# A change to a kernel

A Trainium2 kernel in Tile. Each change is traced through the code before it is run; then its result is given, and at the end why.

## The inputs

From the reference program:

~~~python
D_MODEL = 2048
BATCH = 1
SEQ = 256
DEPTH = 2
N_A = DEPTH // 2
N_B = DEPTH - N_A
POOL_WINDOWS = (2, 4, 8, 16)
N_POOL_GROUPS = len(POOL_WINDOWS)
POOL_GROUP_DIM = D_MODEL // N_POOL_GROUPS
QK_NOPE_DIM = 128
QK_ROPE_DIM = 64
V_HEAD_DIM = 128
N_HEADS = D_MODEL // V_HEAD_DIM
KV_LORA_RANK = D_MODEL // 4
Q_LORA_RANK = ((1536 * D_MODEL // 7168 + 127) // 128) * 128
Q_HEAD_DIM = QK_NOPE_DIM + QK_ROPE_DIM
SM_SCALE = Q_HEAD_DIM ** -0.5
ROPE_THETA = 10000.0
Q_BLOCK = 128
FFN_DIM = ((8 * D_MODEL // 3 + 255) // 256) * 256
N_MOD = 6
EPS = 1e-6
kernel_name = "yoco_pool_mla_adaln_trunk"
_drawn_inputs = setup_inputs
def setup_inputs(seed: int = 0) -> dict:
    key = jax.random.key(seed)
    ks = jax.random.split(key, 32)
    f32 = jnp.float32
    def nrm(k, shape, std):
        return jax.random.normal(k, shape, f32) * std
    def gain(k, shape):
        return 1.0 + 0.02 * jax.random.normal(k, shape, f32)
    D, F, H = D_MODEL, FFN_DIM, N_HEADS
    positions = (jax.random.randint(ks[2], (BATCH, 1), 0, 1024, dtype=jnp.int32)
                 + jnp.arange(SEQ, dtype=jnp.int32)[None, :])
    return {
        "x": nrm(ks[0], (BATCH, SEQ, D), 1.0),
        "c": nrm(ks[1], (BATCH, D), 1.0),
        "positions": positions,
        "mod_w": nrm(ks[3], (DEPTH, D, N_MOD * D), 0.5 * D ** -0.5),
        "mod_b": nrm(ks[4], (DEPTH, N_MOD * D), 0.02),
        "norm_mix": gain(ks[5], (DEPTH, D)),
        "norm_ffn": gain(ks[6], (DEPTH, D)),
        "pool_w": nrm(ks[7], (N_A, N_POOL_GROUPS, POOL_GROUP_DIM, POOL_GROUP_DIM), POOL_GROUP_DIM ** -0.5),
        "pool_scale": gain(ks[8], (N_A, D)),
        "kv_mod_w": nrm(ks[9], (D, 2 * D), 0.5 * D ** -0.5),
        "kv_mod_b": nrm(ks[10], (2 * D,), 0.02),
        "kv_in_norm": gain(ks[11], (D,)),
        "w_dkv": nrm(ks[12], (D, KV_LORA_RANK), D ** -0.5),
        "kv_norm": gain(ks[13], (KV_LORA_RANK,)),
        "w_uk": nrm(ks[14], (KV_LORA_RANK, H * QK_NOPE_DIM), KV_LORA_RANK ** -0.5),
        "w_uv": nrm(ks[15], (KV_LORA_RANK, H * V_HEAD_DIM), KV_LORA_RANK ** -0.5),
        "w_kr": nrm(ks[16], (D, QK_ROPE_DIM), D ** -0.5),
        "w_dq": nrm(ks[17], (N_B, D, Q_LORA_RANK), D ** -0.5),
        "q_norm": gain(ks[18], (N_B, Q_LORA_RANK)),
        "w_uq": nrm(ks[19], (N_B, Q_LORA_RANK, H * Q_HEAD_DIM), Q_LORA_RANK ** -0.5),
        "w_o": nrm(ks[20], (N_B, H * V_HEAD_DIM, D), (H * V_HEAD_DIM) ** -0.5),
        "ffn_gate": nrm(ks[21], (DEPTH, D, F), D ** -0.5),
        "ffn_up": nrm(ks[22], (DEPTH, D, F), D ** -0.5),
        "ffn_down": nrm(ks[23], (DEPTH, F, D), F ** -0.5),
        "final_norm": gain(ks[24], (D,)),
    }
def setup_inputs(seed=0):
    import zlib
    import numpy as np
    out = dict(_drawn_inputs(seed))
    spreads = {}
    factors = {'norm_mix': 8.0,
     'norm_ffn': 6.677,
     'pool_scale': 8.0,
     'kv_mod_b': 8.0,
     'kv_in_norm': 26.648,
     'kv_norm': 33.003,
     'q_norm': 26.88,
     'final_norm': 8.107}
    for name, (base, spread) in spreads.items():
        noise = np.random.default_rng([zlib.crc32(name.encode()), seed]).standard_normal(out[name].shape)
        drawn = base * np.exp(spread * noise) if base else spread * noise
        out[name] = __import__('jax').numpy.asarray(drawn.astype(out[name].dtype))
    for name, factor in factors.items():
        out[name] = (out[name] * factor).astype(out[name].dtype)
    return out
~~~

## The kernel

This version passes the check below.

~~~python
from contextlib import ExitStack, nullcontext
import numpy as np
import concourse.bass as bass
import concourse.tile as tile
from concourse import mybir
from concourse._compat import with_exitstack
F32 = mybir.dt.float32
F32R = mybir.dt.float32r
I32 = mybir.dt.int32
AF = mybir.ActivationFunctionType
ALU = mybir.AluOpType
AX = mybir.AxisListType
P = 128
T = 256
NT = T // P
D = 2048
KD = D // P
CH = 512
ND = D // CH
F = 5632
NF = F // CH
H = 16
NOPE = 128
ROPE = 64
HALF = ROPE // 2
QH = NOPE + ROPE
LORA = 512
KL = LORA // P
SCALE = QH ** -0.5
EPS = 1e-6
WINDOWS = (2, 4, 8, 16)
NEG = -1e30
MAGIC = 12582912.0
C_ID = 0
C_MASK = C_ID + P
C_SWAP = C_MASK + P
C_FREQ = C_SWAP + P
C_SIGN = C_FREQ + 1
C_END = C_SIGN + 1
BAND_W = T + P
FFN_STEPS = "p0 p1 t0 p2 t1 p3 t2 p4 p5 d0 t3 t4 p6 t5 d1 p7 t6 p8 t7 p9 t8 d2 p10 t9 t10 d3".split()
BEGUN = 5
GM_PE = (3, 8, KD - 2, KD - 1)
G0_UNITS, G1_UNITS = 18, 18
LATE, MLA_LATE, WO_LATE = 2, 10, 8
V_C, V_NM, V_NF, V_KVIN, V_KVN, V_QN, V_END = 0, 16, 48, 80, 96, 100, 104
def shape_constants():
    con = np.zeros((P, C_END), np.float32)
    con[:, C_ID:C_ID + P] = np.eye(P, dtype=np.float32)
    q = np.arange(P)
    con[:, C_MASK:C_MASK + P] = np.where(q[None, :] <= q[:, None], 0.0, NEG)
    con[q, C_SWAP + (q ^ HALF)] = 1.0
    freq = (10000.0 ** (-np.arange(0, ROPE, 2, dtype=np.float64) / ROPE)).astype(np.float32)
    con[:, C_FREQ] = freq[q % HALF]
    con[:, C_SIGN] = np.where(q % ROPE < HALF, -1.0, 1.0)
    band = np.zeros((P, len(WINDOWS), BAND_W), np.float32)
    t = np.arange(T)
    for g, w in enumerate(WINDOWS):
        lag = t[None, :] - t[:, None]
        cnt = np.minimum(t + 1, w).astype(np.float32)
        full = np.where((lag >= 0) & (lag < w), np.float32(1.0) / cnt[None, :], np.float32(0.0))
        full = (full - np.eye(T, dtype=np.float32)).astype(np.float32)
        band[:, g, :T] = full[:P]
        band[:, g, T:] = full[P:, P:]
    return con, band.reshape(P, -1)
@with_exitstack
def tile_trunk(ctx: ExitStack, tc: tile.TileContext, a: dict, out: bass.AP):
    nc = tc.nc
    sync, act, dve, pe, pool = nc.sync, nc.scalar, nc.vector, nc.tensor, nc.gpsimd
    const = ctx.enter_context(tc.tile_pool(name="const", bufs=1))
    work = ctx.enter_context(tc.tile_pool(name="work", bufs=1))
    psum = ctx.enter_context(tc.tile_pool(name="psum", bufs=8, space=bass.MemoryType.PSUM))
    n_names = [0]
    def nm(s):
        n_names[0] += 1
        return f"{s}_{n_names[0]}"
    def raw_t(shape, dt=F32):
        return work.tile(shape, dt, tag="raw", bufs=6, name=nm("raw"))
    def hl_t(shape, dt=F32R):
        return work.tile(shape, dt, tag="hl", bufs=6, name=nm("hl"))
    def act_t(shape, dt=F32R):
        return work.tile(shape, dt, tag="act", bufs=8, name=nm("act"))
    def t2k(shape, dt=F32):
        return work.tile(shape, dt, tag="t2k", bufs=7, name=nm("t2k"))
    def small(shape, dt=F32, bufs=4):
        return work.tile(shape, dt, tag="sm", bufs=bufs, name=nm("sm"))
    def ps_t():
        return psum.tile([P, CH], F32, tag="ps", name=nm("ps"))
    con = const.tile([P, C_END], F32, name="con")
    sync.dma_start(con, a["con"])
    ident = con[:, C_ID:C_ID + P]
    mask = con[:, C_MASK:C_MASK + P]
    swap = con[:, C_SWAP:C_SWAP + P]
    ones = const.tile([P, P], F32, name="ones")
    pool.memset(ones, 1.0)
    mhalf = const.tile([P, NT], F32, name="mhalf")
    pool.memset(mhalf, -0.5)
    vrows = t2k([V_END, P])
    sync.dma_start(vrows[V_C:V_C + 16], a["c"].rearrange("b (r q) -> (b r) q", q=P))
    sync.dma_start(vrows[V_NM:V_NM + 32], a["norm_mix"].rearrange("l (r q) -> (l r) q", q=P))
    sync.dma_start(vrows[V_NF:V_NF + 32], a["norm_ffn"].rearrange("l (r q) -> (l r) q", q=P))
    sync.dma_start(vrows[V_KVIN:V_KVIN + 16], a["kv_in_norm"].rearrange("(r q) -> r q", q=P))
    sync.dma_start(vrows[V_KVN:V_KVN + 4], a["kv_norm"].rearrange("(r q) -> r q", q=P))
    sync.dma_start(vrows[V_QN:V_QN + 4], a["q_norm"].rearrange("l (r q) -> (l r) q", q=P))
    vps = ps_t()
    pe.transpose(vps[:, :V_END], vrows, ident[:V_END, :V_END])
    vcol = const.tile([P, V_END], F32, name="vcol")
    dve.tensor_copy(vcol, vps[:, :V_END])
    s_col = const.tile([P, KD], F32, name="s_col")
    act.activation(s_col, vcol[:, V_C:V_C + KD], AF.Silu)
    x = const.tile([P, NT, D], F32, name="x")
    cols = const.tile([P, 10, KD], F32, name="cols")
    class Part:
        def __init__(self, w, b, done):
            self.w, self.b, self.done, self.kt = w, b, done, 0
        def unit(self):
            if self.kt == 0:
                self.acc = work.tile([P, D], F32, tag="acc", bufs=2, name=nm("acc"))
                pool.memset(self.acc, 0.0)
                sync.dma_start(self.acc[0:1, :], self.b)
            r = raw_t([P, D])
            sync.dma_start(r, self.w[self.kt * P:(self.kt + 1) * P, :])
            self.add(r)
            self.kt += 1
            if self.kt == KD:
                self.done(self.acc)
        def add(self, r):
            dve.scalar_tensor_tensor(out=self.acc, in0=r, scalar=s_col[:, self.kt:self.kt + 1],
                                     in1=self.acc, op0=ALU.mult, op1=ALU.add)
    class SharedPart(Part):
        def add(self, r):
            if self.kt == 0:
                self.banks = [ps_t() for _ in range(ND)]
            if self.kt not in GM_PE:
                super().add(r)
                return
            if self.kt == KD - 2:
                for j in range(ND):
                    pe.matmul(self.banks[j], lhsT=ones, rhs=self.acc[:, j * CH:(j + 1) * CH], start=False, stop=False)
            rep = t2k([P, P])
            act.activation(rep, ones, AF.Copy, scale=s_col[:, self.kt:self.kt + 1])
            for j in range(ND):
                pe.matmul(self.banks[j], lhsT=rep, rhs=r[:, j * CH:(j + 1) * CH], start=self.kt == GM_PE[0],
                          stop=self.kt == KD - 1)
    class BlockPart:
        def __init__(self, w, b, col, done, shared):
            self.w, self.b, self.col, self.done, self.shared, self.kt = w, b, col, done, shared, 0
            self.banks = None
        def unit(self):
            pick = slice(self.col, self.col + CH)
            if self.kt == 0:
                self.acc = work.tile([P, 2, CH], F32, tag="acc", bufs=2, name=nm("acc"))
                pool.memset(self.acc, 0.0)
                sync.dma_start(self.acc[0:1], self.b.rearrange("o (i n) -> o i n", i=2)[:, :, pick])
                if self.shared:
                    self.banks = [ps_t() for _ in range(2)]
            r = raw_t([P, 2, 2, CH])
            rows = self.w[self.kt * P:(self.kt + 2) * P, :].rearrange("(k p) (i n) -> p k i n", p=P, i=2)
            for k in range(2):
                sync.dma_start(r[:, k], rows[:, k, :, pick])
            for k in range(2):
                s_ = s_col[:, self.kt + k:self.kt + k + 1]
                if self.shared and k == 1:
                    for i in range(2):
                        pe.matmul(self.banks[i][0:1, :], lhsT=s_, rhs=r[:, k, i, :], start=self.kt == 0,
                                  stop=self.kt == KD - 2)
                else:
                    dve.scalar_tensor_tensor(out=self.acc, in0=r[:, k], scalar=s_, in1=self.acc,
                                             op0=ALU.mult, op1=ALU.add)
            self.kt += 2
            if self.kt == KD:
                self.done(self.acc, self.banks)
    def to_cols(fin):
        def done(acc):
            pt = ps_t()
            for j in range(KD):
                pe.matmul(pt[:, j:j + 1], lhsT=acc[:, j * P:(j + 1) * P], rhs=ones[:, 0:1], start=True, stop=True)
            fin(pt[:, :KD])
        return done
    def shift_to(i):
        return to_cols(lambda pt: dve.tensor_copy(cols[:, i, :], pt))
    def scale_to(i, g):
        return to_cols(lambda pt: dve.scalar_tensor_tensor(
            out=cols[:, i, :], in0=pt, scalar=1.0, in1=vcol[:, g:g + KD], op0=ALU.add, op1=ALU.mult))
    gates = {}
    def gate_to(name):
        def done(acc):
            g = work.tile([P, D], F32, tag="gate", bufs=1, name=nm("gate"))
            for j in range(ND):
                pt = ps_t()
                js = slice(j * CH, (j + 1) * CH)
                pe.matmul(pt, lhsT=ones, rhs=acc[:, js], start=True, stop=True)
                act.activation(g[:, js], pt, AF.Copy)
            gates[name] = g
        return done
    def mod_part(l, i, done):
        cs = slice(i * D, (i + 1) * D)
        return Part(a["mod_w"][l][:, cs], a["mod_b"][l:l + 1, cs], done)
    def kv_part(i, done):
        cs = slice(i * D, (i + 1) * D)
        return Part(a["kv_mod_w"][:, cs], a["kv_mod_b"][None, cs], done)
    C_SM0, C_AM0, C_SF0, C_AF0, C_SKV, C_AKV, C_SM1, C_AM1, C_SF1, C_AF1 = range(10)
    background = []
    def push(part, units=KD):
        background.extend([part] * units)
    def pump(n):
        for _ in range(min(n, len(background))):
            background.pop(0).unit()
    rate, credit, goal = [0.0], [0.0], [10 ** 6]
    def tick():
        credit[0] += rate[0]
        while credit[0] >= 1.0:
            credit[0] -= 1.0
            if len(background) > goal[0]:
                pump(1)
    def plan(left, units):
        pump(len(background) - goal[0])
        goal[0], credit[0] = left, 0.0
        rate[0] = (len(background) - left) / units if units else 0.0
    def split(r, shape):
        tick()
        hi, lo = hl_t(shape), hl_t(shape)
        with tc.high_priority(offset=100):
            act.activation(hi, r, AF.Copy)
        with tc.high_priority(offset=100):
            dve.tensor_tensor(out=lo, in0=r, in1=hi.bitcast(F32), op=ALU.subtract)
        return hi, lo
    early = {}
    def w_unit(src):
        if repr(src) in early:
            return early.pop(repr(src))
        shape = [P, KL, src.shape[1]]
        r = raw_t(shape)
        sync.dma_start(r, src.rearrange("(k p) n -> p k n", p=P))
        return split(r, shape)
    def w_early(src):
        early[repr(src)] = w_unit(src)
    def mm3(dst, sh, sl, wh, wl, first, last):
        pe.matmul(dst, lhsT=sh, rhs=wl, start=first, stop=False)
        pe.matmul(dst, lhsT=sh, rhs=wh, start=False, stop=False)
        pe.matmul(dst, lhsT=sl, rhs=wh, start=False, stop=last)
    def proj_unit(banks, t_, hi, lo, first, last):
        order = [(k, tok) for k in range(KL) for tok in range(NT)]
        if last:
            order.sort(key=lambda o: o[1])
        for k, tok in order:
            ts_ = slice(tok * P, (tok + 1) * P)
            mm3(banks[tok], t_[:, 0, k, ts_], t_[:, 1, k, ts_], hi[:, k, :], lo[:, k, :],
                first and k == 0, last and k == KL - 1)
    def proj(src, tiles):
        banks = [ps_t() for _ in range(NT)]
        for u in range(len(tiles)):
            hi, lo = w_unit(src[u * CH:(u + 1) * CH, :])
            proj_unit(banks, tiles[u], hi, lo, u == 0, u == len(tiles) - 1)
        return banks
    ssq = [None]
    def stat_start():
        ssq[0] = work.tile([P, NT, ND], F32, tag="ssq", bufs=2, name=nm("ssq"))
    def stat_piece(tok, j):
        junk = work.tile([P, CH], mybir.dt.bfloat16, tag="junk", bufs=1, name=nm("junk"))
        act.activation(junk, x[:, tok, j * CH:(j + 1) * CH], AF.Square, accum_out=ssq[0][:, tok, j:j + 1])
    def rsqrt_mean(dst, ss, n):
        v = small([P, NT])
        dve.tensor_scalar(out=v, in0=ss, scalar1=1.0 / n, scalar2=EPS, op0=ALU.mult, op1=ALU.add)
        pool.tensor_tensor(out=dst, in0=v, in1=mhalf, op=ALU.pow)
    def stat_finish():
        with tc.high_priority(offset=2000):
            ss = small([P, NT])
            dve.tensor_reduce(out=ss, in_=ssq[0], axis=AX.X, op=ALU.add)
            rstd = work.tile([P, NT], F32, tag="rstd", bufs=2, name=nm("rstd"))
            rsqrt_mean(rstd, ss, D)
        return rstd
    def scaled(rstd, j):
        pieces = []
        for tok in range(NT):
            xr = t2k([P, CH])
            dve.tensor_scalar(out=xr, in0=x[:, tok, j * CH:(j + 1) * CH], scalar1=rstd[:, tok:tok + 1], scalar2=None,
                              op0=ALU.mult)
            pieces.append(xr)
        return pieces
    def diagonals(rstd):
        dg = t2k([P, NT, P])
        for tok in range(NT):
          with urgent():
            dve.tensor_scalar(out=dg[:, tok, :], in0=ident, scalar1=rstd[:, tok:tok + 1], scalar2=None, op0=ALU.mult)
        return dg
    def modulated(dg, j, targets):
        with urgent() if j == 0 else nullcontext():
            return modulated_(dg, j, targets)
    def modulated_(dg, j, targets):
        tiles = [act_t([P, 2, KL, T]) for _ in targets]
        for h2 in range(2):
            pt = ps_t().rearrange("p (k t) -> p k t", k=2)
            for kk in range(2):
                for tok in range(NT):
                    d0 = j * CH + (2 * h2 + kk) * P
                    pe.matmul(pt[:, kk, tok * P:(tok + 1) * P], lhsT=x[:, tok, d0:d0 + P], rhs=dg[:, tok, :],
                              start=True, stop=True)
            for (ca, cb), t_ in zip(targets, tiles):
                for kk in range(2):
                    k = 2 * h2 + kk
                    scale, bias = (cols[:, i, j * KL + k:j * KL + k + 1] for i in (ca, cb))
                    full = t2k([P, T])
                    act.activation(full, pt[:, kk, :], AF.Identity, scale=scale, bias=bias)
                    act.activation(t_[:, 0, k, :], full, AF.Copy)
                    dve.tensor_tensor(out=t_[:, 1, k, :], in0=full, in1=t_[:, 0, k, :].bitcast(F32), op=ALU.subtract)
        return tiles
    def urgent():
        return tc.high_priority(offset=2000)
    def add_gated(bank, g, tok, j, stat):
        with urgent() if stat else nullcontext():
            add_gated_(bank, g, tok, j, stat)
    def add_gated_(bank, g, tok, j, stat):
        js = slice(j * CH, (j + 1) * CH)
        t_ = t2k([P, CH])
        dve.tensor_tensor(out=t_, in0=bank, in1=g[:, js], op=ALU.mult)
        dve.tensor_tensor(out=x[:, tok, js], in0=x[:, tok, js], in1=t_, op=ALU.add)
        if stat:
            stat_piece(tok, j)
    GATE, UP = range(2)
    def ffn_weights(l):
        return a["ffn_gate"][l], a["ffn_up"][l], a["ffn_down"][l]
    class Begun:
        def __init__(self, w, c, held):
            self.w, self.c, self.held, self.part = w[:, c * CH:(c + 1) * CH], c, held, None
        def block(self, j, t_):
            if not self.held or j == 0:
                self.banks = [ps_t() for _ in range(NT)]
            hi, lo = w_unit(self.w[j * CH:(j + 1) * CH, :])
            ends = not self.held
            proj_unit(self.banks, t_, hi, lo, ends or j == 0, ends or j == ND - 1)
            if not self.held:
                for tok in range(NT):
                    if j == 0:
                        act.activation(self.part[:, tok, :], self.banks[tok], AF.Copy)
                    else:
                        dve.tensor_tensor(out=self.part[:, tok, :], in0=self.banks[tok], in1=self.part[:, tok, :],
                                          op=ALU.add)
        def result(self):
            return [self.banks[tok] if self.held else self.part[:, tok, :] for tok in range(NT)]
    def begin(l, chunks, held):
        begun = {}
        for c in chunks:
            begun[c] = [Begun(w, c, c in held) for w in ffn_weights(l)[:2]]
            if c not in held:
                both = act_t([P, 2, NT, CH], F32)
                for i in range(2):
                    begun[c][i].part = both[:, i]
        return begun
    def ffn(l, hT, gate_name, begun, after_gate, then, last_piece=None):
        wd = ffn_weights(l)[2]
        mids, nat, groups = {}, {}, [[0, 1, 2], [3, 4, 5], [6, 7, 8], [9, 10]]
        group_end = {g[-1]: g for g in groups}
        def project(c, which):
            if c in begun:
                begun[c][which].block(ND - 1, hT[ND - 1])
                return begun[c][which].result()
            return proj(ffn_weights(l)[which][:, c * CH:(c + 1) * CH], hT)
        def transposed(c):
            m = act_t([P, 2, KL, T])
            for tok in range(NT):
                pt = ps_t()
                for f in range(KL):
                    pe.transpose(pt[:, f * P:(f + 1) * P], nat[c][tok][:, f * P:(f + 1) * P], ident)
                v = pt.rearrange("p (f t) -> p f t", f=KL)
                ts_ = slice(tok * P, (tok + 1) * P)
                act.activation(m[:, 0, :, ts_], v, AF.Copy)
                dve.tensor_tensor(out=m[:, 1, :, ts_], in0=v, in1=m[:, 0, :, ts_].bitcast(F32), op=ALU.subtract)
            mids[c] = m
        def down(i):
            g = groups[i]
            if i == 0:
                plan(*after_gate)
            last = g[-1] == NF - 1
            if last:
                stat_start()
            for j in range(ND):
                js = slice(j * CH, (j + 1) * CH)
                banks = [ps_t() for _ in range(NT)]
                for c in g:
                    hi, lo = w_unit(wd[c * CH:(c + 1) * CH, js])
                    proj_unit(banks, mids[c], hi, lo, c == g[0], c == g[-1])
                if last and j == ND - 1:
                    then()
                for tok in range(NT):
                    add_gated(banks[tok], gates[gate_name], tok, j, last)
                    if last and last_piece:
                        last_piece(tok, j)
        def project_chunk(c):
            gb = project(c, GATE)
            nat[c] = []
            for tok in range(NT):
                sg = t2k([P, CH])
                act.activation(sg, gb[tok], AF.Silu)
                nat[c].append(sg)
            ub = project(c, UP)
            for tok in range(NT):
                dve.tensor_tensor(out=nat[c][tok], in0=ub[tok], in1=nat[c][tok], op=ALU.mult)
        for step in FFN_STEPS:
            {"p": project_chunk, "t": transposed, "d": down}[step[0]](int(step[1:]))
        return stat_finish()
    cos_t = const.tile([P, T], F32, name="cos_t")
    sin_t = const.tile([P, T], F32, name="sin_t")
    def rope_tables():
        pos_i = t2k([P, T], I32)
        sync.dma_start(pos_i, a["positions"][0:1, :].to_broadcast([P, T]))
        ang = t2k([P, T])
        dve.tensor_copy(ang, pos_i)
        dve.tensor_scalar(out=ang, in0=ang, scalar1=con[:, C_FREQ:C_FREQ + 1], scalar2=None, op0=ALU.mult)
        two_pi = 2.0 * np.pi
        parts, rest = [], two_pi
        for bits in (4, 11, 19):
            c_ = float(np.floor(rest * 2.0 ** bits) / 2.0 ** bits)
            parts.append(c_)
            rest -= c_
        parts.append(float(rest))
        kk = t2k([P, T])
        for unit in (65536.0, 1.0):
            dve.tensor_scalar(out=kk, in0=ang, scalar1=1.0 / (two_pi * unit), scalar2=MAGIC, op0=ALU.mult, op1=ALU.add)
            dve.tensor_scalar(out=kk, in0=kk, scalar1=MAGIC, scalar2=None, op0=ALU.subtract)
            for c_ in parts:
                dve.scalar_tensor_tensor(out=ang, in0=kk, scalar=-c_ * unit, in1=ang, op0=ALU.mult, op1=ALU.add)
        angc = t2k([P, T])
        dve.tensor_scalar(out=angc, in0=ang, scalar1=float(np.pi / 2), scalar2=None, op0=ALU.add)
        dve.tensor_scalar(out=kk, in0=angc, scalar1=float(np.pi), scalar2=-two_pi, op0=ALU.is_gt, op1=ALU.mult)
        dve.tensor_tensor(out=angc, in0=angc, in1=kk, op=ALU.add)
        for t_ in (ang, angc):
            dve.tensor_scalar(out=t_, in0=t_, scalar1=3.1415925, scalar2=-3.1415925, op0=ALU.min, op1=ALU.max)
        act.activation(cos_t, angc, AF.Sin)
        act.activation(sin_t, ang, AF.Sin)
        dve.tensor_scalar(out=sin_t, in0=sin_t, scalar1=con[:, C_SIGN:C_SIGN + 1], scalar2=None, op0=ALU.mult)
    def rope_start(bank):
        t_ = t2k([P, 2, T])
        act.activation(t_[:, 0, :], bank, AF.Copy)
        return t_
    def rope_end(t_, dsts):
        pt = ps_t()
        pe.matmul(pt[:, :T], lhsT=swap, rhs=t_[:, 0, :], start=True, stop=True)
        dve.tensor_tensor(out=t_[:, 1, :], in0=pt[:, :T], in1=sin_t, op=ALU.mult)
        dve.tensor_tensor(out=t_[:, 0, :], in0=t_[:, 0, :], in1=cos_t, op=ALU.mult)
        for rows, dst in dsts:
            dve.tensor_tensor(out=dst, in0=t_[rows, 0, :], in1=t_[rows, 1, :], op=ALU.add)
    for tok in range(NT):
        sync.dma_start(x[:, tok, :], a["x"][0, tok * P:(tok + 1) * P, :])
    band = hl_t([P, len(WINDOWS), BAND_W], F32)
    sync.dma_start(band, a["band"].rearrange("p (g n) -> p g n", g=len(WINDOWS)))
    psc = hl_t([P, D], F32)
    stat_start()
    for tok in range(NT):
        for j in range(ND):
            stat_piece(tok, j)
    rstd = stat_finish()
    push(mod_part(0, 0, shift_to(C_SM0)))
    push(mod_part(0, 1, scale_to(C_AM0, V_NM)))
    pump(KD)
    flat = hl_t([P, len(WINDOWS), T], F32)
    pooled = [act_t([P, 2, KL, T], F32) for _ in range(2)]
    for g in range(ND):
        pieces = scaled(rstd, g)
        pt = ps_t()
        pe.matmul(pt[:, :T], lhsT=ones, rhs=band[:, g, :T], start=True, stop=False)
        pe.matmul(pt[:, P:T], lhsT=ones, rhs=band[:, g, T:], start=False, stop=True)
        act.activation(flat[:, g, :], pt[:, :T], AF.Copy)
        for h2 in range(2):
            pt = ps_t().rearrange("p (k t) -> p k t", k=2)
            for i in range(2):
                ks = slice((2 * h2 + i) * P, (2 * h2 + i + 1) * P)
                pe.matmul(pt[:, i, :], lhsT=pieces[0][:, ks], rhs=band[:, g, :T], start=True, stop=False)
                pe.matmul(pt[:, i, P:T], lhsT=pieces[1][:, ks], rhs=band[:, g, T:], start=False, stop=True)
            act.activation(pooled[g // 2][:, g % 2, 2 * h2:2 * h2 + 2, :], pt, AF.Copy)
    rope_tables()
    pump(KD)
    wp = []
    for g in range(ND):
        wp.append(act_t([P, KL, CH], F32))
        sync.dma_start(wp[g], a["pool_w"][0, g].rearrange("(k p) n -> p k n", p=P))
    ps_row = t2k([P, CH])
    for j in range(ND):
        sync.dma_start(ps_row[j * 32:j * 32 + 1, :], a["pool_scale"][0:1, j * CH:(j + 1) * CH])
    for j in range(ND):
        pt = ps_t()
        pe.matmul(pt, lhsT=ones[j * 32:j * 32 + 1, :], rhs=ps_row[j * 32:j * 32 + 1, :], start=True, stop=True)
        act.activation(psc[:, j * CH:(j + 1) * CH], pt, AF.Copy)
    cs = slice(2 * D, 3 * D)
    gm = SharedPart(a["mod_w"][0][:, cs], a["mod_b"][0:1, cs], None)
    def gm_done(acc):
        g = work.tile([P, D], F32, tag="gate", bufs=1, name=nm("gate"))
        for j in range(ND):
            js = slice(j * CH, (j + 1) * CH)
            dve.tensor_tensor(out=g[:, js], in0=gm.banks[j], in1=psc[:, js], op=ALU.mult)
        gates["pool"] = g
    gm.done = gm_done
    push(gm)
    y = [act_t([P, D], F32) for _ in range(NT)]
    for g in range(ND):
        d_ = pooled[g // 2][:, g % 2]
        for k in range(KL):
            kt = g * KL + k
            sh = t2k([P, T])
            act.activation(sh, flat[:, g, :], AF.Copy, scale=cols[:, C_SM0, kt:kt + 1])
            dve.scalar_tensor_tensor(out=d_[:, k, :], in0=d_[:, k, :], scalar=cols[:, C_AM0, kt:kt + 1], in1=sh,
                                     op0=ALU.mult, op1=ALU.add)
        for tok in range(NT):
            pt = ps_t()
            for k in range(KL):
                pe.matmul(pt, lhsT=d_[:, k, tok * P:(tok + 1) * P], rhs=wp[g][:, k, :], start=k == 0, stop=k == KL - 1)
            act.activation(y[tok][:, g * CH:(g + 1) * CH], pt, AF.Copy)
        pump(KD // ND)
    stat_start()
    for g in range(ND):
        for tok in range(NT):
            add_gated(y[tok][:, g * CH:(g + 1) * CH], gates["pool"], tok, g, True)
    rstd = stat_finish()
    def sf_block(l, j, cshift, cscale, shared=False):
        def done(acc, banks):
            pt = ps_t()
            rows = []
            if banks:
                for bank in banks:
                    rows.append(t2k([P, CH]))
                    act.activation(rows[-1][0:1, :], bank[0:1, :], AF.Copy)
            for i in range(2):
                for k in range(KL):
                    dst, ks = pt[:, i * KL + k:i * KL + k + 1], slice(k * P, (k + 1) * P)
                    pe.matmul(dst, lhsT=acc[:, i, ks], rhs=ones[:, 0:1], start=True, stop=not rows)
                    if rows:
                        pe.matmul(dst, lhsT=rows[i][0:1, ks], rhs=ones[0:1, 0:1], start=False, stop=True)
            js = slice(j * KL, (j + 1) * KL)
            g0 = V_NF + l * KD + j * KL
            dve.tensor_copy(cols[:, cshift, js], pt[:, :KL])
            dve.scalar_tensor_tensor(out=cols[:, cscale, js], in0=pt[:, KL:2 * KL], scalar=1.0,
                                     in1=vcol[:, g0:g0 + KL], op0=ALU.add, op1=ALU.mult)
        cs = slice(3 * D, 5 * D)
        return BlockPart(a["mod_w"][l][:, cs], a["mod_b"][l:l + 1, cs], j * CH, done, shared)
    def start_ffn(l, rstd, cshift, cscale, late):
        dg = diagonals(rstd)
        begun = begin(l, range(BEGUN), (0,))
        hT = []
        for j in range(ND):
            hT += modulated(dg, j, [(cscale, cshift)])
            if j < ND - 1:
                todo = KD // 2 if j + 1 >= ND - late else 0
                for n, (c, which) in enumerate((c, w) for c in begun for w in (GATE, UP)):
                    begun[c][which].block(j, hT[j])
                    if todo:
                        pump(1)
                        todo -= 1
                pump(todo)
        return hT, begun
    for j in range(ND):
        push(sf_block(0, j, C_SF0, C_AF0, j == 0), KD // 2)
    pump(KD // 2)
    push(mod_part(0, 5, gate_to("ffn0")))
    push(kv_part(0, shift_to(C_SKV)))
    push(kv_part(1, scale_to(C_AKV, V_KVIN)))
    push(mod_part(1, 0, shift_to(C_SM1)))
    push(mod_part(1, 1, scale_to(C_AM1, V_NM + KD)))
    push(mod_part(1, 2, gate_to("mla")))
    for j in range(ND):
        push(sf_block(1, j, C_SF1, C_AF1), KD // 2)
    push(mod_part(1, 5, gate_to("ffn1")))
    n_ffn1, n_blocks, n_mix = KD, KD // 2, KD
    n_late = n_ffn1 + LATE * n_blocks
    n_all = n_ffn1 + ND * n_blocks + n_mix
    hT, begun = start_ffn(0, rstd, C_SF0, C_AF0, ND - 1)
    plan(n_all + 4 * KD, G0_UNITS)
    def then_attention():
        plan(n_all + MLA_LATE, 0)
        for j in range(2):
            w_early(a["w_dkv"][j * CH:(j + 1) * CH, :])
    rstd = ffn(0, hT, "ffn0", begun, (n_all + MLA_LATE, 82), then_attention)
    plan(n_all, 8)
    dg = diagonals(rstd)
    hkv = [modulated(dg, j, [(C_AKV, C_SKV)])[0] for j in range(ND)]
    wkr = raw_t([P, KD, ROPE])
    sync.dma_start(wkr, a["w_kr"].rearrange("(k p) n -> p k n", p=P))
    wkr_h, wkr_l = hl_t([P, KD, 2, ROPE]), hl_t([P, KD, 2, ROPE])
    for i in range(2):
        act.activation(wkr_h[:, :, i, :], wkr, AF.Copy)
        dve.tensor_tensor(out=wkr_l[:, :, i, :], in0=wkr, in1=wkr_h[:, :, i, :].bitcast(F32), op=ALU.subtract)
    ckv = proj(a["w_dkv"], hkv)
    krb = ps_t()
    for k in range(KD):
        th, tl = (hkv[k // KL][:, i, k % KL, :] for i in range(2))
        wh, wl = (w[:, k].rearrange("p i n -> p (i n)") for w in (wkr_h, wkr_l))
        pe.matmul(krb[:, :T], lhsT=wl, rhs=th, start=k == 0, stop=False)
        pe.matmul(krb[:, :T], lhsT=wh, rhs=th, start=False, stop=False)
        pe.matmul(krb[:, :T], lhsT=wh, rhs=tl, start=False, stop=k == KD - 1)
    kr_t = rope_start(krb[:, :T])
    def latent(banks, g):
        ss = small([P, NT])
        for tok in range(NT):
            junk = work.tile([P, CH], mybir.dt.bfloat16, tag="junk", bufs=1, name=nm("junk"))
            act.activation(junk, banks[tok], AF.Square, accum_out=ss[:, tok:tok + 1])
        r = small([P, NT])
        rsqrt_mean(r, ss, LORA)
        t_ = act_t([P, 2, KL, T])
        nat = []
        for tok in range(NT):
            n_ = t2k([P, CH])
            dve.tensor_scalar(out=n_, in0=banks[tok], scalar1=r[:, tok:tok + 1], scalar2=None, op0=ALU.mult)
            nat.append(n_)
        for h2 in range(2):
            pt = ps_t().rearrange("p (k t) -> p k t", k=2)
            for kk in range(2):
                for tok in range(NT):
                    pe.transpose(pt[:, kk, tok * P:(tok + 1) * P],
                                 nat[tok][:, (2 * h2 + kk) * P:(2 * h2 + kk + 1) * P], ident)
            for kk in range(2):
                k = 2 * h2 + kk
                gcol = vcol[:, g + k:g + k + 1]
                act.activation(t_[:, 0, k, :], pt[:, kk, :], AF.Copy, scale=gcol)
                dve.scalar_tensor_tensor(out=t_[:, 1, k, :], in0=pt[:, kk, :], scalar=gcol,
                                         in1=t_[:, 0, k, :].bitcast(F32), op0=ALU.mult, op1=ALU.subtract)
        return t_
    ckvT = latent(ckv, V_KVN)
    KG = 4
    def keys_values(g):
        mem = act_t([P, 2 * KG * T], F32)
        kT = mem[:, :KG * T].rearrange("p (h t) -> p h t", h=KG)
        v = mem[:, KG * T:].rearrange("p (t n) -> p t n", t=NT)
        gs = slice(g * KG * P, (g + 1) * KG * P)
        hi, lo = w_unit(a["w_uk"][:, gs])
        head_T(kT, KG, lambda h, k: hi[:, k, h * P:(h + 1) * P], lambda h, k: lo[:, k, h * P:(h + 1) * P], ckvT)
        vb = proj(a["w_uv"][:, gs], [ckvT])
        for tok in range(NT):
            act.activation(v[:, tok, :], vb[tok], AF.Copy)
        return kT, v
    def head_T(dst, n, wh, wl, t_):
        for h0 in range(0, n, 2):
            pt = ps_t().rearrange("p (h t) -> p h t", h=2)
            for h in range(2):
                for k in range(KL):
                    pe.matmul(pt[:, h, :], lhsT=wl(h0 + h, k), rhs=t_[:, 0, k, :], start=k == 0, stop=False)
                    pe.matmul(pt[:, h, :], lhsT=wh(h0 + h, k), rhs=t_[:, 0, k, :], start=False, stop=False)
                    pe.matmul(pt[:, h, :], lhsT=wh(h0 + h, k), rhs=t_[:, 1, k, :], start=False, stop=k == KL - 1)
            act.activation(dst[:, h0:h0 + 2, :], pt, AF.Copy)
    kv = [keys_values(g) for g in range(H // KG - 1)]
    krT = const.tile([P, 2, T], F32, name="krT")
    pool.memset(krT, 0.0)
    rope_end(kr_t, [(slice(0, ROPE), krT[0:ROPE, 0, :]), (slice(ROPE, P), krT[ROPE:P, 1, :])])
    plan(n_all - n_mix - WO_LATE, 14)
    hmx = [modulated(dg, j, [(C_AM1, C_SM1)])[0] for j in range(ND)]
    cq = proj(a["w_dq"][0], hmx)
    kv.append(keys_values(H // KG - 1))
    cqT = latent(cq, V_QN)
    HG = 2
    w_uq = a["w_uq"][0]
    class Heads:
        pass
    def project_heads(g):
        o = Heads()
        n = HG * T
        if g % 2 == 0:
            q_mem[0] = act_t([P, 2, n + T], F32)
        mem = q_mem[0][:, g % 2, :]
        o.qT = mem[:, :n].rearrange("p (h t) -> p h t", h=HG)
        o.qrT = mem[:, n:]
        kT, v = kv[g * HG // KG]
        h0 = g * HG % KG
        o.kT, o.v = kT[:, h0:h0 + HG, :], v[:, :, h0 * P:(h0 + HG) * P]
        rq = raw_t([P, KL, HG * QH])
        sync.dma_start(rq, w_uq[:, g * HG * QH:(g + 1) * HG * QH].rearrange("(k p) n -> p k n", p=P))
        tick()
        q_h, q_l = ([t_[:, :KL * HG * NOPE].rearrange("p (k h n) -> p k h n", k=KL, h=HG),
                     t_[:, KL * HG * NOPE:].rearrange("p (k h n) -> p k h n", k=KL, h=HG)]
                    for t_ in (hl_t([P, KL * HG * QH]), hl_t([P, KL * HG * QH])))
        src = rq.rearrange("p k (h n) -> p k h n", h=HG)
        with tc.high_priority(offset=100):
            for i, ns in ((1, slice(NOPE, QH)), (0, slice(0, NOPE))):
                act.activation(q_h[i], src[:, :, :, ns], AF.Copy)
                dve.tensor_tensor(out=q_l[i], in0=src[:, :, :, ns], in1=q_h[i].bitcast(F32), op=ALU.subtract)
        qb = ps_t()
        for k in range(KL):
            wh, wl = (w[1][:, k].rearrange("p h n -> p (h n)") for w in (q_h, q_l))
            pe.matmul(qb[:, :T], lhsT=wl, rhs=cqT[:, 0, k, :], start=k == 0, stop=False)
            pe.matmul(qb[:, :T], lhsT=wh, rhs=cqT[:, 0, k, :], start=False, stop=False)
            pe.matmul(qb[:, :T], lhsT=wh, rhs=cqT[:, 1, k, :], start=False, stop=k == KL - 1)
        t_ = rope_start(qb[:, :T])
        head_T(o.qT, HG, lambda h, k: q_h[0][:, k, h, :], lambda h, k: q_l[0][:, k, h, :], cqT)
        def finish():
            rope_end(t_, [(slice(0, P), o.qrT)])
        o.finish = finish
        return o
    def probabilities(o, h):
        sp = ps_t()
        kTh, qTh = o.kT[:, h, :], o.qT[:, h, :]
        kr, qr = krT[:, h, :], o.qrT
        pe.matmul(sp[:, 0:P], lhsT=qTh[:, 0:P], rhs=kTh[:, 0:P], start=True, stop=False)
        pe.matmul(sp[:, 0:P], lhsT=qr[:, 0:P], rhs=kr[:, 0:P], start=False, stop=True)
        pe.matmul(sp[:, P:3 * P], lhsT=qTh[:, P:T], rhs=kTh, start=True, stop=False)
        pe.matmul(sp[:, P:3 * P], lhsT=qr[:, P:T], rhs=kr, start=False, stop=True)
        s_ = t2k([P, 3, P])
        act.activation(s_[:, 1, :], sp[:, P:2 * P], AF.Copy, scale=SCALE)
        for b in (0, 2):
            dve.scalar_tensor_tensor(out=s_[:, b, :], in0=sp[:, b * P:(b + 1) * P], scalar=SCALE, in1=mask,
                                     op0=ALU.mult, op1=ALU.add)
        nmx = small([P, 3])
        dve.tensor_reduce(out=nmx, in_=s_, axis=AX.X, op=ALU.max, negate=True)
        dve.tensor_tensor(out=nmx[:, 1:2], in0=nmx[:, 1:2], in1=nmx[:, 2:3], op=ALU.min)
        ls = small([P, NT])
        act.activation(s_[:, 0, :], s_[:, 0, :], AF.Exp, bias=nmx[:, 0:1], accum_out=ls[:, 0:1])
        act.activation(s_[:, 1:3, :], s_[:, 1:3, :], AF.Exp, bias=nmx[:, 1:2], accum_out=ls[:, 1:2])
        rl = small([P, NT])
        dve.reciprocal(rl, ls)
        act.activation(s_[:, 0, :], s_[:, 0, :], AF.Copy, scale=rl[:, 0:1])
        dve.tensor_scalar(out=s_[:, 1:3, :], in0=s_[:, 1:3, :], scalar1=rl[:, 1:2], scalar2=None, op0=ALU.mult)
        return s_
    def turned(s_):
        pp = ps_t()
        for b in range(3):
            pe.transpose(pp[:, b * P:(b + 1) * P], s_[:, b, :], ident)
        pT = t2k([P, 3 * P])
        act.activation(pT, pp[:, :3 * P], AF.Copy)
        return pT
    def weighted(o, pT, ob, h):
        hs = slice(h * P, (h + 1) * P)
        pe.matmul(ob[:, h, :], lhsT=o.v[:, 0, hs], rhs=pT[:, 0:T], start=True, stop=False)
        pe.matmul(ob[:, h, P:T], lhsT=o.v[:, 1, hs], rhs=pT[:, T:3 * P], start=False, stop=True)
    q_mem = [None]
    oT = []
    def output(g, o, probs):
        if g % 2 == 0:
            oT.append(act_t([P, 2, KL, T]))
        ob = ps_t().rearrange("p (h t) -> p h t", h=HG)
        for h in range(HG):
            weighted(o, probs[h], ob, h)
        hs = slice((g % 2) * HG, (g % 2 + 1) * HG)
        act.activation(oT[-1][:, 0, hs, :], ob, AF.Copy)
        dve.tensor_tensor(out=oT[-1][:, 1, hs, :], in0=ob, in1=oT[-1][:, 0, hs, :].bitcast(F32), op=ALU.subtract)
    pairs = H // HG
    heads = [project_heads(g) for g in range(2)]
    for o in heads:
        o.finish()
    late = None
    for g in range(pairs + 1):
        if g < pairs:
            probs = [probabilities(heads[g], h) for h in range(HG)]
        if late:
            turn = [turned(s_) for s_ in late]
        if g + 2 < pairs:
            heads.append(project_heads(g + 2))
        if late:
            output(g - 1, heads[g - 1], turn)
        if g + 2 < pairs:
            heads[-1].finish()
        late = probs
    plan(n_late, 14)
    stat_start()
    for j in range(ND):
        ob = proj(a["w_o"][0][:, j * CH:(j + 1) * CH], oT)
        if j == ND - 2:
            plan(n_late, 0)
        if j == ND - 1:
            for w in ffn_weights(1)[:2]:
                w_early(w[0:CH, 0:CH])
        for tok in range(NT):
            add_gated(ob[tok], gates["mla"], tok, j, True)
    rstd = stat_finish()
    hT, begun = start_ffn(1, rstd, C_SF1, C_AF1, LATE)
    plan(0, G1_UNITS)
    fn = act_t([P, D], F32)
    ends = []
    def last_piece(tok, j):
        js = slice(j * CH, (j + 1) * CH)
        if not ends:
            ends.extend(act_t([P, D], F32) for _ in range(NT))
            sync.dma_start(fn, a["final_norm"][None, :].to_broadcast([P, D]))
        dve.tensor_tensor(out=ends[tok][:, js], in0=x[:, tok, js], in1=fn[:, js], op=ALU.mult)
    rstd = ffn(1, hT, "ffn1", begun, (0, 0), lambda: None, last_piece)
    for tok in range(NT):
        for half in range(2):
            hs = slice(half * D // 2, (half + 1) * D // 2)
            r_ = rstd[:, tok:tok + 1]
            if half == 0:
                act.activation(ends[tok][:, hs], ends[tok][:, hs], AF.Copy, scale=r_)
            else:
                dve.tensor_scalar(out=ends[tok][:, hs], in0=ends[tok][:, hs], scalar1=r_, scalar2=None, op0=ALU.mult)
            sync.dma_start(out[0, tok * P:(tok + 1) * P, hs], ends[tok][:, hs])
_INS = ["x", "c", "positions", "mod_w", "mod_b", "norm_mix", "norm_ffn", "pool_w", "pool_scale", "kv_mod_w", "kv_mod_b",
        "kv_in_norm", "w_dkv", "kv_norm", "w_uk", "w_uv", "w_kr", "w_dq", "q_norm", "w_uq", "w_o", "ffn_gate", "ffn_up",
        "ffn_down", "final_norm"]
def kernel(**inputs):
    import concourse.bacc as bacc
    from concourse.bass_utils import run_bass_kernel_spmd
    nc = bacc.Bacc("TRN2", target_bir_lowering=False, num_devices=1, dynamic_dma_scratch_size=1024)
    con, band = shape_constants()
    arrays, aps = {}, {}
    for name, v in [(n, inputs[n]) for n in _INS] + [("con", con), ("band", band)]:
        v = np.ascontiguousarray(v)
        arrays[f"in_{name}_dram"] = v
        aps[name] = nc.dram_tensor(f"in_{name}_dram", v.shape, mybir.dt.from_np(v.dtype), kind="ExternalInput").ap()
    out = nc.dram_tensor("out_0_dram", (1, T, D), F32, kind="ExternalOutput").ap()
    with tile.TileContext(nc) as tc:
        tile_trunk(tc, aps, out)
    r = run_bass_kernel_spmd(nc, [arrays], core_ids=[0])
    return r.results[0]["out_0_dram"]
~~~

## The check

Each version is built for the chip and then run in the instruction-level simulator with its race detector on. The run must end, and the outputs must be finite and agree with the reference within bounds. A version can fail by a data race, a semaphore race, a deadlock, NaN or inf, wrong values, a read of memory that it has not written, or a refusal by the build. The simulator fills memory that was never written with NaN and refuses most reads of bytes that still belong to an earlier tile. Tile gives a tile its slot at its first write; tiles of one tag take their slots in the order in which the code first writes them, while other ready work may be reordered; a deadlock over slots is found when the kernel is built.

## Change 1, to the kernel above

~~~diff
--- before.py
+++ after.py
@@ -40,7 +40,7 @@
 BAND_W = T + P
 FFN_STEPS = "p0 p1 t0 p2 t1 p3 t2 p4 p5 d0 t3 t4 p6 t5 d1 p7 t6 p8 t7 p9 t8 d2 p10 t9 t10 d3".split()
 BEGUN = 5
-GM_PE = (3, 8, KD - 2, KD - 1)
+GM_PE = (KD - 2, KD - 1)
 G0_UNITS, G1_UNITS = 18, 18
 LATE, MLA_LATE, WO_LATE = 2, 10, 8
 V_C, V_NM, V_NF, V_KVIN, V_KVN, V_QN, V_END = 0, 16, 48, 80, 96, 100, 104
@@ -468,12 +468,6 @@
                 pe.matmul(pt[:, i, :], lhsT=pieces[0][:, ks], rhs=band[:, g, :T], start=True, stop=False)
                 pe.matmul(pt[:, i, P:T], lhsT=pieces[1][:, ks], rhs=band[:, g, T:], start=False, stop=True)
             act.activation(pooled[g // 2][:, g % 2, 2 * h2:2 * h2 + 2, :], pt, AF.Copy)
-    rope_tables()
-    pump(KD)
-    wp = []
-    for g in range(ND):
-        wp.append(act_t([P, KL, CH], F32))
-        sync.dma_start(wp[g], a["pool_w"][0, g].rearrange("(k p) n -> p k n", p=P))
     ps_row = t2k([P, CH])
     for j in range(ND):
         sync.dma_start(ps_row[j * 32:j * 32 + 1, :], a["pool_scale"][0:1, j * CH:(j + 1) * CH])
@@ -481,6 +475,12 @@
         pt = ps_t()
         pe.matmul(pt, lhsT=ones[j * 32:j * 32 + 1, :], rhs=ps_row[j * 32:j * 32 + 1, :], start=True, stop=True)
         act.activation(psc[:, j * CH:(j + 1) * CH], pt, AF.Copy)
+    rope_tables()
+    pump(KD)
+    wp = []
+    for g in range(ND):
+        wp.append(act_t([P, KL, CH], F32))
+        sync.dma_start(wp[g], a["pool_w"][0, g].rearrange("(k p) n -> p k n", p=P))
     cs = slice(2 * D, 3 * D)
     gm = SharedPart(a["mod_w"][0][:, cs], a["mod_b"][0:1, cs], None)
     def gm_done(acc):
~~~

### Trace

1. The diff, in order.
 - Hunk 1: `GM_PE` goes from `(3, 8, KD - 2, KD - 1)` to `(KD - 2, KD - 1)`, that is (14, 15). It is read only in `SharedPart.add`, and touches the four `banks` (tag "ps", 8 slots), `rep` (tag "t2k"), `self.acc`, and the start flag.
 - Hunks 2 and 3: the `ps_row` DMAs, four matmuls and four copies into `psc` now stand before `rope_tables()`, `pump(KD)` and the `wp` loads. Tags "t2k", "ps", "hl" and "act" are touched, with shapes unchanged.

2. Moved block, operands. `psc = hl_t([P, D], F32)` is created before the statistics, and `ones` is memset at the top. `ps_row` is made inside the moved block, and its four rows 0, 32, 64, 96 are DMA-written before `rhs=ps_row[j * 32:j * 32 + 1, :]` reads exactly those rows. Every name exists at the new place.

3. Moved block, slots. In "hl" the first writes are band, then flat (inside the g loop), then psc, both before and after the move: three of six slots. In "t2k", `ps_row` now precedes `pos_i, ang, kk, angc`; its readers are four matmuls that wait for its own DMAs, for `ones` and for their "ps" slots, so the slot comes free. In "act" the order stays pooled (2), wp (4), y (2), eight of eight. Nothing in the moved block waits on `rope_tables` or on the pump, so no slot cycle appears.

4. Do the moved matmuls collide in PSUM? Each j takes its own `ps_t()`, a full 2 KiB bank, with start and stop both True. Row positions 0, 32, 64, 96 therefore go to different banks, which the Trainium skill's PSUM page requires of different row tiles that write at the same time. This closes.

5. `SharedPart`, trip kt = 0. `unit` memsets `acc` and loads the bias into row 0. `add` calls `ps_t()` four times, which writes nothing. 0 is not in (14, 15), so `super().add(r)` accumulates on the vector engine. Trips 3 and 8 now do the same, where previously each sent four matmuls to the banks. Trip 13 does likewise; `acc` then holds bias plus the products of k-tiles 0 to 13.

6. Trip kt = 14. The membership test holds, and `if self.kt == KD - 2:` holds too. First come four matmuls `lhsT=ones, rhs=self.acc[...]`, `start=False, stop=False`. After them, `rep` is built and four matmuls are issued with `start=self.kt == GM_PE[0]`. `GM_PE[0]` is now 14, so this flag is True. Previously it was True at kt = 3, before the `acc` matmuls.

7. What does start=True do to the sum just placed? The PSUM page says that a first matmul clears the written bits over the whole bank in the quadrants it writes and overwrites its elements. Both matmuls cover all 128 partitions and 512 columns of `banks[j]`, and TensorE writes land in issue order. The `acc` sum is replaced, not added to. No line adds `acc` again: at kt = 15 only `rep` times r is added, with start False and stop True.

8. Where does the loss go? `gm_done` ignores its `acc` argument and computes `in0=gm.banks[j], in1=psc[:, js]`. So `gates["pool"]` holds only k-tiles 14 and 15, 256 of 2048 contraction rows, without the bias. `add_gated` multiplies every element of `y` by this gate and adds it to `x`, ahead of everything later. About seven eighths of the gate's terms are missing; the pool branch carries `pool_scale` times 8, and the error reaches the output through the residual and the later norms.

9. What do the start=False matmuls meet before that? They are now the first writes of the four gate banks. In code order the eight previous "ps" tiles are the y accumulators, two for each g in 0 to 3, each 512 columns wide with bits set. Thus the `acc` matmul would accumulate on a former tile's finite numbers. Can that stop the run? If the simulator counts an accumulate as a read of the earlier tile's bytes, it is refused there; the printed code does not settle this. If not, by the flags alone the stale sum is erased by step 7 and no NaN survives.

10. Slots with the late banks. The four gate banks are filled in the pump after g = 3 and freed by `gm_done`; the y tiles are freed by their copies to `y`. Eight slots suffice, and no wait forms a cycle. `rep` adds t2k tiles at two trips instead of four.

11. Weighing. The moved block is harmless. The start flag placed after the `acc` matmuls discards most of the gate on every schedule, giving finite but wrong numbers. Ahead of it stands a possible refusal of the accumulation onto old bank contents, less certain than the loss. The forecast is wrong values, with a stale-read refusal as the alternative.

Verdict before the run: it gives wrong values (chance of passing: 2 in 100).

### Result

The version read memory that it had not written, or went out of bounds.

~~~text
RuntimeError: Attempt to read data for psum tensor ps_99_419 (id: 22) accessed memory that's potentially conflicting with
  - ps_95_402 (line 88, id: 20)
~~~

## Trying a fix

Steps 6 and 9 found this. Counting the name helper's numbers, ps_99 is `banks[0]` and ps_95 the g = 0, tok = 0 accumulator; the ids 22 and 20 fit. The `start=False` matmul of `acc` is the refused access. The bank's opening matmul must precede it.

~~~diff
--- before.py
+++ after.py
@@ -135,7 +135,4 @@
                 super().add(r)
                 return
-            if self.kt == KD - 2:
-                for j in range(ND):
-                    pe.matmul(self.banks[j], lhsT=ones, rhs=self.acc[:, j * CH:(j + 1) * CH], start=False, stop=False)
             rep = t2k([P, P])
             act.activation(rep, ones, AF.Copy, scale=s_col[:, self.kt:self.kt + 1])
@@ -143,4 +140,7 @@
                 pe.matmul(self.banks[j], lhsT=rep, rhs=r[:, j * CH:(j + 1) * CH], start=self.kt == GM_PE[0],
                           stop=self.kt == KD - 1)
+            if self.kt == KD - 2:
+                for j in range(ND):
+                    pe.matmul(self.banks[j], lhsT=ones, rhs=self.acc[:, j * CH:(j + 1) * CH], start=False, stop=False)
     class BlockPart:
         def __init__(self, w, b, col, done, shared):
~~~

At kt = 14 each gate bank is now opened by the `rep` matmul with start True, then `acc` with k-tiles 0 to 13 and the bias is added, and kt = 15 adds the last tile and stops. No stale bank is read and no term is lost or counted twice. Tile counts and first-write order of each tag stay as they were. The remaining risk is a slot or timing fault behind the moved `psc` block, which the trace cleared. Chance of passing: 94 in 100.

The patched version passed the check.

The pass confirms that opening each gate bank with the `rep` matmul ends the stale read; by the code it also keeps the `acc` sum. The patch cures both faults and keeps both parts of the change. "The bank's opening matmul must precede it" is too strong: the `acc` matmul could itself open the bank with start True, if `rep` then did not. The patched version was not run on a chip.

## Why change 1 failed

By the Trainium skill's PSUM page, a matmul without the start flag adds where the written bit is set, and a later one with the flag overwrites its elements. The refusal of the stale read is the checker's. Before the change the banks were opened at kt = 3 with `start=True`, ahead of the `acc` matmuls.

A chip would be harmed, by the same rules (not run): it would add onto the stale sum, then overwrite it, losing the bias and k-tiles 0 to 13.

The trace in hindsight. Step 11 went wrong by ranking the lost sum above the stale read. Step 9 rightly saw that "the `acc` matmul would accumulate on a former tile's finite numbers". It left the outcome open with "the printed code does not settle this", and named the right condition. The stated check refuses most reads of bytes that still belong to an earlier tile, and the message shows that this accumulation counts as such a read.

Step 6 places the `acc` matmuls before the `rep` matmuls on the same engine, so the refusal comes before any wrong gate is made. "Less certain" in step 11 was assumed, not checked.

The second fault, the overwritten sum of steps 7 and 8, is real by the printed flags but was never reached in the failing run.

To carry over. When a change removes, moves or reorders the matmuls that opened an accumulation group, find the new first write of each bank: if its start flag is False on a reused PSUM slot whose written bits are set, it reads the earlier tile, and that read comes before any loss caused by a later start=True.
